# A change to a kernel

A Trainium2 kernel in raw Bass. Each change is traced through the code before it is run; then its result is given, and at the end why.

## The inputs

From the reference program:

~~~python
D_MODEL = 2048
BATCH = 1
SEQ = 512
DEPTH = 1
HG_HEADS = 8
HG_HEAD_DIM = 128
HG_WIDTH = HG_HEADS * HG_HEAD_DIM
ML_HEADS = 4
ML_QK_DIM = 128
ML_V_DIM = 256
ML_QK_WIDTH = ML_HEADS * ML_QK_DIM
ML_V_WIDTH = ML_HEADS * ML_V_DIM
ML_CONV = 4
CHUNK = 64
D_FF = 5632
FFN_CONV = 3
EPS = 1e-6
SPLIT_SIZES = (HG_WIDTH, HG_WIDTH, HG_WIDTH, HG_WIDTH, 2 * ML_QK_WIDTH, ML_V_WIDTH, ML_V_WIDTH, ML_HEADS, ML_HEADS, D_MODEL, D_MODEL)
IN_WIDTH = sum(SPLIT_SIZES)
FG_OFFSET = sum(SPLIT_SIZES[:8])
kernel_name = "hybrid_hgrn2_mlstm_convffn_block"
_drawn_inputs = setup_inputs
def setup_inputs(seed: int = 0) -> dict:
    key = jax.random.key(seed)
    ks = jax.random.split(key, 24)
    f32 = jnp.float32
    def nrm(k, shape, scale):
        return jax.random.normal(k, shape, f32) * scale
    def gains(k, shape):
        return 1.0 + nrm(k, shape, 0.05)
    b_in = nrm(ks[6], (DEPTH, IN_WIDTH), 0.02)
    b_in = b_in.at[:, FG_OFFSET:FG_OFFSET + ML_HEADS].add(jnp.linspace(3.0, 6.0, ML_HEADS, dtype=f32))
    return {
        "x": nrm(ks[0], (BATCH, SEQ, D_MODEL), 1.0),
        "norm_mix_pre": gains(ks[1], (DEPTH, D_MODEL)),
        "norm_mix_post": gains(ks[2], (DEPTH, D_MODEL)),
        "norm_ffn_pre": gains(ks[3], (DEPTH, D_MODEL)),
        "norm_ffn_post": gains(ks[4], (DEPTH, D_MODEL)),
        "w_in": nrm(ks[5], (DEPTH, D_MODEL, IN_WIDTH), D_MODEL ** -0.5),
        "b_in": b_in,
        "hg_lb_logits": nrm(ks[7], (DEPTH + 1, HG_WIDTH), 0.1),
        "hg_norm": gains(ks[8], (DEPTH, HG_WIDTH)),
        "ml_conv_w": nrm(ks[9], (DEPTH, ML_CONV, 2 * ML_QK_WIDTH), ML_CONV ** -0.5),
        "ml_conv_b": nrm(ks[10], (DEPTH, 2 * ML_QK_WIDTH), 0.02),
        "ml_norm": gains(ks[11], (DEPTH, ML_V_WIDTH)),
        "w_up_a": nrm(ks[12], (DEPTH, HG_WIDTH, D_MODEL), HG_WIDTH ** -0.5),
        "w_up_b": nrm(ks[13], (DEPTH, ML_V_WIDTH, D_MODEL), ML_V_WIDTH ** -0.5),
        "w_out": nrm(ks[14], (DEPTH, D_MODEL, D_MODEL), D_MODEL ** -0.5),
        "ffn_w_gate": nrm(ks[15], (DEPTH, D_MODEL, D_FF), D_MODEL ** -0.5),
        "ffn_w_up": nrm(ks[16], (DEPTH, D_MODEL, D_FF), D_MODEL ** -0.5),
        "ffn_conv_w": nrm(ks[17], (DEPTH, FFN_CONV, D_FF), FFN_CONV ** -0.5),
        "ffn_conv_b": nrm(ks[18], (DEPTH, D_FF), 0.02),
        "ffn_w_down": nrm(ks[19], (DEPTH, D_FF, D_MODEL), D_FF ** -0.5),
    }
def setup_inputs(seed=0):
    import zlib
    import numpy as np
    out = dict(_drawn_inputs(seed))
    spreads = {}
    factors = {'hg_lb_logits': 6.629, 'ml_conv_b': 6.63, 'ffn_conv_b': 4.901}
    for name, (base, spread) in spreads.items():
        noise = np.random.default_rng([zlib.crc32(name.encode()), seed]).standard_normal(out[name].shape)
        drawn = base * np.exp(spread * noise) if base else spread * noise
        out[name] = __import__('jax').numpy.asarray(drawn.astype(out[name].dtype))
    for name, factor in factors.items():
        out[name] = (out[name] * factor).astype(out[name].dtype)
    return out
~~~

## The kernel

This version passes the check below. Parts that the changes do not touch are left out, as marked.

~~~python
from contextlib import ExitStack
import concourse.bass as bass
from concourse import mybir
ALU = mybir.AluOpType
ACT = mybir.ActivationFunctionType
AX = mybir.AxisListType
F32 = mybir.dt.float32
F32R = mybir.dt.float32r
ds = bass.ds
P = 128
D = 2048
T = 512
KT = D // P
TT = T // P
CHUNK = 64
HG_H, HG_W = 8, 1024
ML_H, ML_V, ML_W = 4, 256, 1024
# ... lines 18 to 21 left out
SCALE = float(P) ** -0.5
C_Q, C_F, C_I, C_G, C_QK, C_V, C_O, C_IG, C_GA, C_GB = 0, 1024, 2048, 3072, 4096, 5120, 6144, 7168, 7176, 9224
# ... lines 24 to 42 left out
PB = 0
PB_GATES = 56
# ... lines 45 to 52 left out
def build(nc, x, norm_mix_pre, norm_mix_post, norm_ffn_pre, norm_ffn_post, w_in, b_in, hg_lb_logits, hg_norm,
          ml_conv_w, ml_conv_b, ml_norm, w_up_a, w_up_b, w_out, ffn_w_gate, ffn_w_up, ffn_conv_w, ffn_conv_b,
          ffn_w_down, out):
    x_d = x.rearrange("b t d -> (b t) d")
    out_d = out.rearrange("b t d -> (b t) d")
    def ktiles(w):
        return w.rearrange("l (j p) n -> p (l j) n", p=P)
    w_in_d, w_out_d, w_gate_d, w_up_d, w_down_d = map(ktiles, (w_in, w_out, ffn_w_gate, ffn_w_up, ffn_w_down))
    up_a_d, up_b_d = ktiles(w_up_a), ktiles(w_up_b)
    def row_on_all(v, a, n):
        return v[0:1, a:a + n].broadcast_to([P, n])
    gates_d = nc.dram_tensor("merge_gates", (2, KT, P, T), F32).ap()
    with ExitStack() as ctx:
        def sb(name, shape, dt=F32):
            return ctx.enter_context(nc.sbuf_tensor(name, shape, dt))
        def sem(name):
            return ctx.enter_context(nc.semaphore(name))
        h_hi = sb("h_hi", [P, KT, T], F32R)
        h_lo = sb("h_lo", [P, KT, T], F32R)
# ... lines 72 to 75 left out
        ident = sb("ident", [P, P])
        small = sb("small", [P, 264])
# ... lines 78 to 81 left out
        with ExitStack() as over:
            def at(name, kb, dt=F32R):
                return over.enter_context(nc.sbuf_tensor(name, [P, kb * KB], dt))
            yb_hi, ya_hi, ya_lo, _, yb_lo = (at(n, 16) for n in ("yb_hi", "ya_hi", "ya_lo", "gap1", "yb_lo"))
        with ExitStack() as over:
            def at(name, kb, dt=F32R):
                return over.enter_context(nc.sbuf_tensor(name, [P, kb * KB], dt))
# ... lines 89 to 97 stand in the diff
            return arena[:, a:a + n]
        def f32(r):
            return r.bitcast(F32)
        n_x = ar(0, 2 * D).rearrange("p (s d) -> p s d", s=2)
        n_gain = ar(16, D)
# ... lines 103 to 110 stand in the diff
        W8 = HG_H * P
        hg_b, hg_on, hg_e1, hg_e2, hg_e3, hg_at, hg_ke0, hg_ke1, hg_sa, hg_sb = (
            ar(48 + 4 * i, W8) for i in range(10))
        hg_mask = ar(88, T)
        gate_a = ar(90, T)
        vbias_hg = hg_at
# ... lines 117 to 119 left out
        v_ml = ar(64, TT * ML_W).rearrange("p (n c) -> p n c", n=TT)
        row_m, row_r2, row_b, row_a, row_w, row_r3, row_t = (arena[0:ML_H, i * T:(i + 1) * T] for i in range(7))
        ml_k, ml_q, ml_d, ml_kw0, ml_kw1 = (ar(4 + 2 * i, T) for i in range(5))
        ml_sq = ar(4, ML_W)
# ... lines 124 to 129 stand in the diff
        g_y = ar(84, T)
        gate_b = ar(14, T)
        m_gates = ar(48, 8 * T).rearrange("p (s g d t) -> p s g d t", s=2, g=2, d=2)
        m_a = ar(80, T)
        m_b = ar(82, T)
        m_sum = ar(84, 2 * T).rearrange("p (s t) -> p s t", s=2)
        x1 = ar(0, TT * D).rearrange("p (n d) -> p n d", n=TT)
        acc = ar(32, TT * D).rearrange("p (n d) -> p n d", n=TT)
        g_pre2 = ar(32, D)
        x_rows = ar(40, TT * D).rearrange("p (n d) -> p n d", n=TT)
# ... lines 140 to 142 left out
        ff_c = ar(84.5, T)
        ff_v = ar(86.5, T)
        z_gain = raw[:, 0, :]
        z_junk = ar(80, 512)
# ... lines 147 to 155 stand in the diff
        rstd = small[:, 200:208]
        neg_half = small[:, 208:216]
        dec = small[:, 216:232].rearrange("p (h c) -> p h c", c=2)
        den = small[:, 232:240]
# ... lines 160 to 164 left out
        ps = ctx.enter_context(nc.psum_tensor("ps", [P, 8, 512], F32))
# ... lines 166 to 180 left out
        gain_loaded = sem("gain_loaded")
        prm_loaded = sem("prm_loaded")
# ... lines 183 to 187 left out
        ms_ready = sem("ms_ready")
        rstd_ready = sem("rstd_ready")
        xn_ready = sem("xn_ready")
# ... lines 191 to 193 left out
        vg_loaded = sem("vg_loaded")
        gates_done = sem("gates_done")
        vchain = sem("vchain")
        achain = sem("achain")
        tok_done = sem("tok_done")
        tok_evac = sem("tok_evac")
        vb_loaded = sem("vb_loaded")
# ... lines 201 to 207 left out
        a_o, g_sq, v_ms, g_r, v_on, p_ot, a_ot = (sem(n) for n in ("a_o", "g_sq", "v_ms", "g_r", "v_on", "p_ot", "a_ot"))
# ... lines 209 to 212 left out
        r_in, r_rows, r_e, r_cols, r_cols_sb, r_act = (sem(n) for n in ("r_in", "r_rows", "r_e", "r_cols", "r_cols_sb", "r_act"))
# ... lines 214 to 221 left out
        o_evac = sem("o_evac")
        o_sq = sem("o_sq")
        x2_loaded = sem("x2_loaded")
        wg_loaded, wg_split, mem_zero, lb_done, v_dec, v_red = (sem(n) for n in ("wg_loaded", "wg_split", "mem_zero", "lb_done", "v_dec", "v_red"))
        r_ms, r_pow, r_x1, r_x1v, r_sq2, r_ms2, r_pow2 = (sem(n) for n in ("r_ms", "r_pow", "r_x1", "r_x1v", "r_sq2", "r_ms2", "r_pow2"))
        gp_loaded = sem("gp_loaded")
# ... lines 228 to 234 left out
        dn_done = sem("dn_done")
# ... lines 236 to 243 stand in the diff
                sp.wait_ge(lo_ready, u + 1)
                j, n = src.shape[1], src.shape[2]
                sp.dma_start(raw[:, s, :].rearrange("p (j n) -> p j n", j=j), src).then_inc(raw_loaded[s], 16)
                assert j * n == U
            def columns(first, units, w, c0, width=P):
# ... lines 249 to 255 left out
            def load_x(t):
                sp.wait_ge(xn_ready, t + 1)
                sp.dma_start(n_x[:, t % 2, :], x_d[t * P:(t + 1) * P, :]).then_inc(x_loaded[t % 2], 16)
# ... lines 259 to 264 stand in the diff
            load_x(2)
# ... lines 266 to 287 left out
                    load(U_FF + FF_UNITS * i + 2 * FG + d, d % 2, w_down_d[:, ds(FG * i, FG), 512 * d:512 * d + 512])
# ... lines 289 to 296 stand in the diff
        @block.tensor
        def _(pe):
            pe.sem_inc(unit_done, RING)
# ... lines 300 to 302 left out
            def split_ready(u, part):
                if part == 0:
                    pe.wait_ge(hi_ready, u + 1)
                else:
                    pe.wait_ge(lo_ready, u + 1 + RING)
            def cm_unit(u, n, s, k_hi=h_hi, k_lo=h_lo):
# ... lines 309 to 315 left out
                for j in range(KT):
                    last = pe.matmul(ps[:, 6 + s, :], w[1][:, j, :], k_hi[:, j, :], start=False, stop=(j == KT - 1))
# ... lines 318 to 354 left out
            def first_units(n, q):
# ... lines 356 to 359 left out
                tok = slice(n * P, n * P + P)
# ... lines 361 to 372 left out
            for q in (2, 3):
                split_ready(q, 0)
                split_ready(q, 1)
                tm_products(0, q % 2, h_hi, h_lo, 4 * q, 4, False, q == 3, None, tok_done)
            pe.wait_ge(h_lo_ready, 4 + 16)
            pe.wait_ge(prm_loaded, 16 * 11)
            pe.transpose(ps[:, 4, 0:128], prow[:, 0, :], ident[:, :])
# ... lines 380 to 395 stand in the diff
            qd, ki, ke = heads(hg_e1), heads(hg_e2), heads(hg_e3)
            at_, ke0, ke1, sa, sb_, on = map(heads, (hg_at, hg_ke0, hg_ke1, hg_sa, hg_sb, hg_on))
            with pe.Fori(0, TT) as i:
# ... lines 399 to 418 left out
                for h in range(HG_H):
                    mm = pe.matmul(hO_[0:CHUNK, h, :], qd[:, h, 0:CHUNK], sa[:, h, :], start=False, stop=False,
                                   skip_group_check=True)
# ... lines 422 to 427 left out
                for h in range(HG_H):
                    mm = pe.matmul(hO_[CHUNK:P, h, :], qd[:, h, CHUNK:P], sb_[:, h, :], start=False, stop=True,
                                   skip_group_check=True)
# ... lines 431 to 433 left out
                for h in range(HG_H):
                    mm = pe.transpose(hT_[:, h, :], on[:, h, :], ident[:, :])
                mm.then_inc(p_ot, 1)
# ... lines 437 to 448 stand in the diff
                    pe.wait_ge(r_e, 3)
                    for n in range(TT):
                        for k, row in enumerate((row_a, row_w, row_r3)):
# ... lines 452 to 460 left out
            with pe.Fori(0, TT) as i:
# ... lines 462 to 498 left out
                for h in range(ML_H):
                    pe.matmul(mX[:, h, :], kw1[:, h, :], v_ml[:, ds(i, 1), h * ML_V:(h + 1) * ML_V], start=True, stop=True)
                    pe.matmul(ps[:, 3, UN1(h)], kw1[:, h, :], ones_col[:, 0:1], start=False, stop=False,
                              skip_group_check=True)
                for h in range(ML_H):
                    pe.matmul(mN[CHUNK:P, h, :], qst[:, h, CHUNK:P], cb[:, h, :], start=False, stop=True,
                              skip_group_check=True)
# ... lines 506 to 517 left out
            with pe.Fori(0, 4) as i:
                for h in range(2):
                    pe.wait_ge(up_evac, 2 * i + h + 1)
                    for s, (y_h, y_l) in enumerate(((ya_hi, ya_lo), (yb_hi, yb_lo))):
                        if s == 1:
                            pe.wait_ge(y_lo, 1 + 16)
                            pe.wait_ge(cm_evac, N_O + NU_O + 2)
                        u = U_UP + 4 * i + 2 * h + s
                        split_ready(u, 0)
                        split_ready(u, 1)
                        w = [t[:, s, :].rearrange("p (j n) -> p j n", j=8) for t in (w_hi, w_lo)]
                        for d in range(2):
                            for a, (wk, yk) in enumerate(((0, y_h), (0, y_l), (1, y_h))):
                                for j in range(8):
                                    mm = pe.matmul(ps[:, 4 * h + 2 * s + d, :], w[wk][:, j, d * P:(d + 1) * P], yk[:, j, :],
                                                   start=(a == 0 and j == 0), stop=(a == 2 and j == 7))
                        mm.then_inc(unit_done, 1)
            pe.wait_ge(up_evac, 2 + 7)
            with pe.Fori(0, 4) as i:
                tm_block(U_OUT + 4 * i, o_evac, 4 * i, o_tok_done, lambda q: pe.wait_ge(m_lo, 1 + 4 * (q + 1)))
            def first_hidden(n, s):
# ... lines 539 to 543 left out
                tok = slice(n * 2 * P, (n + 1) * 2 * P)
# ... lines 545 to 597 left out
        def _(act):
# ... lines 599 to 611 left out
            for t in range(TT):
                act.wait_ge(x_loaded[t % 2], 16 * (t // 2) + 16)
                act.wait_ge(ms_ready, t + 1)
# ... lines 615 to 618 left out
            un_i = units_of(U_I, 4)
            for i in range(2):
# ... lines 621 to 629 stand in the diff
            def columns(first, units, evac):
                un = units_of(first, 2)
                with act.Fori(0, units // 2) as i:
# ... lines 633 to 641 left out
            def into(dst, func, col):
                def evac(m, bank, s):
# ... lines 644 to 653 stand in the diff
                act.wait_ge(v_scan, i + 1)
                act.wait_ge(p_o1, i + 1)
                act.activation(hg_e1, hg_b, ACT.Exp).then_inc(a_exp, 1)
                act.activation(hg_e2, hg_b, ACT.Exp, scale=-1.0).then_inc(a_exp, 1)
                act.wait_ge(v_d3, i + 1)
                act.activation(hg_e3, hg_e3, ACT.Exp).then_inc(a_exp, 1)
            def gate_unit(i, k, u0, n0, tmp, which):
                m = 4 * i + k
                act.wait_ge(unit_done, u0 + m + 1 + RING)
                act.wait_ge(gate_stored, 16 * (KT * which + m) + 16)
                act.activation(tmp, ps[:, 6 + k % 2, :], ACT.Sigmoid,
                               bias=prm[:, ds(PB_GATES + KT * which + m, 1)]).then_inc(cm_evac, 1)
# ... lines 666 to 698 left out
            def gating(func, col, y_part, n0):
                def evac(h, bank, s):
                    act.wait_ge(y_mul, n0 + h + 1)
                    act.activation(g_act[:, s, :], bank, func, bias=prm[:, ds(col + h, 1)]).then_inc(cm_evac, 1)
                    act.wait_ge(y_mul, n0 + h + 3)
                    act.copy(y_part[:, ds(h, 1), :].rearrange("p a t -> p (a t)"), g_y).then_inc(y_hi, 1)
                return evac
            columns(U_G, NU_G, gating(ACT.Silu, 24, ya_hi, 0))
            def evac_qk(m, bank, s):
                act.wait_ge(qk_conv_s, m + 1)
# ... lines 709 to 719 stand in the diff
                            act.activation(row, row, ACT.Exp, scale=sign).then_inc(r_e, 1)
            def ml_prep(i):
                act.wait_ge(b_p1, i + 1)
                act.wait_ge(b_ms, i + 1)
                act.activation(heads(ml_k, ML_H), qk_all[:, ML_H:2 * ML_H, ds(i * P, P)], ACT.Copy,
                               scale=SCALE).then_inc(b_kst, 1)
            ml_prep(0)
            un_gb = units_of(U_GB, 4)
            def ml_step(i, last):
                split_hi(*un_gb(i, 1))
                act.wait_ge(b_d, i + 1)
                act.activation(ml_d, ml_d, ACT.Exp, scale=-1.0).then_inc(b_dx, 1)
# ... lines 732 to 788 left out
            x1_square(3)
            turned_hi(TT + 2, t_banks)
            turned_hi(TT + 3, t_banks)
            un_ff = units_of(U_FF, FF_UNITS)
            def mlp_step(i, first=False, last=False):
                u0 = U_FF + FF_UNITS * i
                for f in range(FG):
                    bank = (4, 6, 0, 2)[f]
# ... lines 797 to 800 left out
                    act.copy(ff_pad[:, 0, 2:2 + T], ps[:, bank, :]).then_inc(ff_gate, 1)
# ... lines 802 to 805 left out
                    act.copy(act_hi[:, f, :], ff_v).then_inc(ff_hi, 1)
                for d in range(4):
                    if not (last and d == 3):
                        split_hi(*un_ff(i, 2 * FG + d + 1))
                    if last:
                        for n in range(TT):
                            act.wait_ge(dn_evac, 16 + 16 * i + 4 * d + n + 1)
                            if d or n:
                                act.wait_ge(z_sq, 4 * d + n)
                            act.activation(z_junk, acc[:, n, 512 * d:512 * d + 512], ACT.Square,
                                           accum_out=ss[:, 4 * n + d:4 * n + d + 1]).then_inc(z_sq, 1)
            mlp_step(0, first=True)
            with act.Fori(1, FF_STEPS - 1) as i:
                mlp_step(i)
            mlp_step(FF_STEPS - 1, last=True)
        @block.gpsimd
        def _(pool):
            pool.memset(ident[:, :], 0.0).then_inc(consts, 1)
            pool.memset(neg_half, -0.5).then_inc(mem_zero, 1)
            pool.wait_ge(consts, 1)
            pool.affine_select(out=ident[:, :], in_=ident[:, :], compare_op=ALU.not_equal, fill=1.0, base=0,
# ... lines 827 to 830 left out
            rows = [(0, PB, tile_rows(b_in[:, 0:C_IG])), (0, PB_GATES, tile_rows(b_in[:, C_GA:C_GA + 2 * D])),
                    (0, PLB, tile_rows(hg_lb_logits)), (0, PHG, tile_rows(hg_norm)), (0, PML, tile_rows(ml_norm)),
# ... lines 833 to 844 stand in the diff
            pool.wait_ge(mem_zero, 1)
            with pool.Fori(0, 2) as i:
                for s in range(2):
# ... lines 848 to 854 stand in the diff
            pool.wait_ge(consts_v, 1)
# ... lines 856 to 858 left out
            for i in range(TT):
                pool.wait_ge(a_at, 2 * i + 2)
                pool.affine_select(out=heads(hg_at), in_=heads(hg_at), compare_op=ALU.is_ge, fill=0.0, base=0,
# ... lines 862 to 867 stand in the diff
            for i in range(TT):
# ... lines 869 to 874 left out
                power(4).then_inc(b_r, 1)
            pool.wait_ge(gate_stored, 16 + 16 * 2 * KT)
# ... lines 877 to 882 left out
                                       .rearrange("d p t -> p d t")).then_inc(mg_loaded[s], 16)
            pool.wait_ge(mg_used, 2 + 8)
            pool.wait_ge(m_lo, 1 + KT)
            pool.dma_start(g_post, row_on_all(norm_mix_post, 0, D)).then_inc(gp_loaded, 16)
            pool.dma_start(g_pre2, row_on_all(norm_ffn_pre, 0, D)).then_inc(gp_loaded, 16)
            pool.dma_start(x_rows, x_d.rearrange("(n p) d -> p n d", p=P)).then_inc(x2_loaded, 16)
            for what, n in (("mix", 0), ("mix", 1), ("x1", 0), ("mix", 2), ("mix", 3), ("x1", 1), ("x1", 2), ("x1", 3)):
                if what == "mix":
                    pool.wait_ge(r_ms, n + 1)
                    power(1, n).then_inc(r_pow, 1)
                else:
                    pool.wait_ge(ms_ready, 1 + TT + n + 1)
                    power(1, 4 + n).then_inc(rstd_ready, 1)
            pool.wait_ge(sq_done, 2 * TT)
            pool.memset(ff_pad[:, 0, 0:2], 0.0).then_inc(z_free, 1)
# ... lines 898 to 903 stand in the diff
                          (y_mul, 2), (y_lo, 1), (qk_conv_s, 1), (b_ms, 1), (b_h, 1), (mg_used, 2), (up_evac, 2),
                          (ff_conv, 1), (dn_evac, 16)):
                dve.sem_inc(s_, n)
            def split_lo(u, rnd, s):
                dve.wait_ge(hi_ready, u + 1)
                dve.tensor_tensor(w_lo[:, s, :], raw[:, s, :], f32(w_hi[:, s, :]), ALU.subtract).then_inc(lo_ready, 1)
            made = [0]
            def then(ins):
                made[0] += 1
                ins.then_inc(vchain, 1)
                dve.wait_ge(vchain, made[0])
# ... lines 915 to 924 left out
            def turned_lo(t, banks):
                n = t % TT
                for g in range(4):
                    dve.wait_ge(h_hi_ready, 4 * t + g + 1)
                    rows, tok = slice(4 * g, 4 * g + 4), slice(n * P, (n + 1) * P)
# ... lines 930 to 940 left out
            def columns(first, units, work):
# ... lines 942 to 949 left out
            def f_affine(h, s, i):
                dve.wait_ge(cm_evac, N_F + h + 3)
                dve.tensor_scalar(flat(f_all, h), flat(f_all, h), omlb[:, ds(h, 1)], lb[:, ds(h, 1)], ALU.mult,
                                  ALU.add).then_inc(f_ready, 1)
            def v_block(i, first, v_all, bias, b0, between=None, q0=0):
# ... lines 955 to 959 left out
                for n in range(TT):
# ... lines 961 to 963 left out
                        dve.wait_ge(unit_done, first + 4 * i + 4 + RING)
# ... lines 965 to 974 stand in the diff
                    then(dve.tensor_tensor(lb_t[:, 0:8], prm[:, PLB:PLB + 8], prm[:, PLB + 8:PLB + 16], ALU.max))
# ... lines 976 to 982 stand in the diff
                    then(dve.tensor_scalar(omlb, lb, -1.0, 1.0, ALU.mult, ALU.add))
# ... lines 984 to 1000 stand in the diff
                dve.wait_ge(a_ln, i + 1)
                dve.tensor_tensor_scan(hg_b[:, 0:T], hg_mask, hg_e3[:, 0:T], 0.0, ALU.mult, ALU.add)
                dve.tensor_tensor_scan(hg_b[:, T:2 * T], hg_mask, hg_e3[:, T:2 * T], 0.0, ALU.mult,
                                       ALU.add).then_inc(v_scan, 1)
                dve.wait_ge(v_scan, i + 1)
                dve.tensor_tensor(chunks(hg_e3), chunks(hg_b)[:, :, CHUNK - 1:CHUNK].broadcast_to([P, 2 * HG_H, CHUNK]),
                                  chunks(hg_b), ALU.subtract).then_inc(v_d3, 1)
# ... lines 1008 to 1032 left out
            def hg_state(new, old, c, update):
                for h in range(HG_H):
                    ins = dve.scalar_tensor_tensor(out=heads(new)[:, h, :], in0=heads(old)[:, h, :], scalar=dec[:, h, c:c + 1],
# ... lines 1036 to 1073 left out
            def qk_conv_tile(m, s, i):
                dve.wait_ge(cm_evac, N_QK + m + 3)
                dve.wait_ge(qk_ready, m + 1)
                dve.tensor_scalar(qk_conv, qk_pre[:, 3:3 + T], prm[:, ds(PCW + 24 + m, 1)], prm[:, ds(PCB + m, 1)],
                                  ALU.mult, ALU.add).then_inc(v_conv, 1)
                for n, k in enumerate((2, 1, 0)):
                    dve.wait_ge(v_conv, 3 * m + n + 1)
                    dve.scalar_tensor_tensor(out=qk_conv, in0=qk_pre[:, k:k + T], scalar=prm[:, ds(PCW + 8 * k + m, 1)],
# ... lines 1082 to 1087 stand in the diff
                span, end = slice(c * CHUNK, (c + 1) * CHUNK), slice((c + 1) * CHUNK - 1, (c + 1) * CHUNK)
                then(dve.tensor_tensor_scan(row_m[:, span], row_a[:, span], row_a[:, span], m_prev[:, c:c + 1], ALU.max,
                                            ALU.max))
                then(dve.tensor_tensor(m_prev[:, c + 1:c + 2], row_b[:, end], row_m[:, end], ALU.add))
            def rows_step(q):
# ... lines 1093 to 1104 stand in the diff
                    dve.tensor_tensor(chunks(row_w), chunks(row_a), chunks(row_m)[:, :, CHUNK - 1:CHUNK]
                                      .broadcast_to([ML_H, NC, CHUNK]), ALU.subtract)
                    dve.tensor_tensor(row_r3, row_b, row_m, ALU.add).then_inc(r_act, 1)
# ... lines 1108 to 1111 left out
            dve.wait_ge(vb_loaded, 32)
# ... lines 1113 to 1122 left out
            def ml_state(new, old, c, n_old, n_new, un0):
# ... lines 1124 to 1126 left out
                for h in range(ML_H):
                    ins = dve.scalar_tensor_tensor(out=nstate[:, n_new + h:n_new + h + 1], in0=nstate[:, n_old + h:n_old + h + 1],
# ... lines 1129 to 1131 left out
            def ml_step(i, last):
# ... lines 1133 to 1141 left out
                for c in range(2):
                    a, b = c * CHUNK, (c + 1) * CHUNK
                    ins = dve.tensor_tensor(kq[c][a:b, :, :], mKT[a:b, :, :],
# ... lines 1145 to 1180 left out
            def merge(i, j, s):
# ... lines 1182 to 1185 left out
                for d in range(2):
# ... lines 1187 to 1196 left out
                    dve.tensor_tensor(flat(h_lo, 2 * j + d), m_sum[:, d, :], f32(flat(h_hi, 2 * j + d)),
                                      ALU.subtract).then_inc(m_lo, 1)
# ... lines 1199 to 1204 left out
            def out_evac(i, n):
                dve.wait_ge(o_sq, 4 * i + n + 1)
                dve.tensor_tensor(x1[:, n, ds(512 * i, 512)], ps[:, n, :], g_post[:, ds(512 * i, 512)], ALU.mult)\
                    .then_inc(o_evac, 1)
            with dve.Fori(0, 3) as i:
                for q in range(4):
                    split_lo(*un_out(i, q + 1))
                dve.wait_ge(gp_loaded, 32)
                for n in range(TT):
                    out_evac(i, n)
            for q in range(4):
                split_lo(*un_out(3, q + 1))
            def mix_ms(n):
                out_evac(3, n)
                then(dve.tensor_reduce(ms[:, n:n + 1], ss[:, 4 * n:4 * n + 4], AX.X, ALU.add))
                dve.tensor_scalar(ms[:, n:n + 1], ms[:, n:n + 1], 1.0 / D, EPS, ALU.mult, ALU.add).then_inc(r_ms, 1)
            def x1_rows(n):
                dve.wait_ge(r_pow, n + 1)
                dve.wait_ge(o_evac, 4 + 12 + n + 1)
                dve.scalar_tensor_tensor(out=x1[:, n, :], in0=x1[:, n, :], scalar=rstd[:, n:n + 1], in1=x_rows[:, n, :],
                                         op0=ALU.mult, op1=ALU.add).then_inc(r_x1, 1)
            def x1_norm(n):
                row_ms(TT + n, ss2[:, n:n + 1], 4 + n)
                row_scale(TT + n, x1[:, n, :], g_pre2, x_rows[:, n, :], 4 + n)
            t_banks = (6, 7, 0, 1)
            dve.wait_ge(x2_loaded, 16)
            mix_ms(0)
            x1_rows(0)
            mix_ms(1)
            x1_norm(0)
# ... lines 1235 to 1248 left out
            def mlp_step(i, first=False, last=False):
# ... lines 1250 to 1271 left out
                for d in range(4):
# ... lines 1273 to 1275 left out
                    for n in range(TT):
# ... lines 1277 to 1280 left out
                        part = acc[:, n, 512 * d:512 * d + 512]
                        if first:
                            dve.tensor_copy(part, ps[:, b0 + n, :]).then_inc(dn_evac, 1)
                        else:
# ... lines 1285 to 1293 stand in the diff
                    dve.wait_ge(gf_loaded, 16)
                    part = acc[:, n, 512 * d:512 * d + 512]
                    dve.tensor_tensor(part, part, z_gain[:, 512 * d:512 * d + 512], ALU.mult).then_inc(z_y, 1)
            def final_rows(n):
                dve.wait_ge(z_sq, 12 + n + 1)
                then(dve.tensor_reduce(ms[:, n:n + 1], ss[:, 4 * n:4 * n + 4], AX.X, ALU.add))
                dve.tensor_scalar(ms[:, n:n + 1], ms[:, n:n + 1], 1.0 / D, EPS, ALU.mult, ALU.add).then_inc(z_ms, 1)
# ... lines 1301 to 1310 stand in the diff
            with dve.Fori(1, FF_STEPS - 1) as i:
# ... lines 1312 to 1333 left out
~~~

## The check

Each version is built for the chip and then run in the instruction-level simulator with its race detector on. The run must end, and the outputs must be finite and agree with the reference within bounds. A version can fail by a data race, a semaphore race, a deadlock, NaN or inf, wrong values, a read of memory that it has not written, or a refusal by the build. The simulator fills memory that was never written with NaN and refuses most reads of bytes that still belong to an earlier tile. The race detector takes semaphore waits and drains, with what follows from them, as order. Queue order serves between TensorE's matmuls and transposes, except in the row-tile case below; on another engine it does not order a compute instruction's write after an earlier compute instruction's read, whatever the distance. It also counts as data races, when nothing orders them, two engines on one PSUM bank and 32-partition quadrant, reads included; two matmuls from different row tiles of one tiling mode into one bank and quadrant; and two Pool instructions in which different Q7 cores both read or both write the same 16 partitions, the cores being counted from each operand's start partition. A wait on an engine's compute instruction covers its earlier compute instructions. Most reads of SBUF or PSUM bytes last written under another tensor's name are refused, padding included.

## Change 1, to the kernel above

~~~diff
--- before.py
+++ after.py
@@ -89,9 +89,9 @@
             at("gap2", 64)
             act_hi, act_lo = at("act_hi", 8), at("act_lo", 8)
         ctx.enter_context(nc.sbuf_tensor("arena_keep", [P, ARENA], F32))
-        act_hi_flat, act_lo_flat = act_hi, act_lo
         def tiles(t):
             return t[:, :].rearrange("p (j t) -> p j t", t=T)
+        yb_lo_flat = yb_lo
         ya_hi, ya_lo, yb_hi, yb_lo, act_hi, act_lo = map(tiles, (ya_hi, ya_lo, yb_hi, yb_lo, act_hi, act_lo))
         def ar(kb, n):
             a = int(kb * KB)
@@ -103,8 +103,6 @@
         n_xn = ar(24, 2 * D).rearrange("p (s d) -> p s d", s=2)
         n_junk = ar(40, D)
         prow = ar(48, 3 * P).rearrange("p (s c) -> p s c", s=3)
-        wg_raw = ar(56, KT * 8).rearrange("p (j n) -> p j n", n=8)
-        wg_hi, wg_lo = (t[:, 0:KT * 8].rearrange("p (j n) -> p j n", n=8) for t in (act_hi_flat, act_lo_flat))
         q_all = ar(0, HG_H * T).rearrange("p (h t) -> p h t", h=HG_H)
         f_all = ar(16, HG_H * T).rearrange("p (h t) -> p h t", h=HG_H)
         v_hg = ar(32, TT * HG_W).rearrange("p (n c) -> p n c", n=TT)
@@ -124,6 +122,9 @@
         ml_ca, ml_cb, ml_h = (ar(80 + 4 * i, ML_W) for i in range(3))
         mask_row = arena[0:ML_H, 14 * KB:14 * KB + T]
         vbias_ml = ml_h
+        wg_raw = ar(48, KT * P).rearrange("p (j n) -> p j n", j=KT)
+        wg_hi, wg_lo = (yb_lo_flat[:, s * KT * P:(s + 1) * KT * P].rearrange("p (j n) -> p j n", j=KT) for s in range(2))
+        COLS_WG = ((0, 32, 0), (32, 32, ML_H), (64, 64, 2 * ML_H))
         qk_pre = ar(80, T + 3)
         qk_conv = ar(83, T)
         g_act = ar(80, 2 * T).rearrange("p (s t) -> p s t", s=2)
@@ -147,9 +148,7 @@
         lb = small[:, 0:8]
         omlb = small[:, 8:16]
         lb_t = small[:, 16:40]
-        G = small[:, 40:72].rearrange("p (n c) -> p n c", n=TT)
-        gbias = small[:, 72:80]
-        gl = small[:, 80:128].rearrange("p (k n c) -> p k n c", k=3, n=TT)
+        gbias = small[:, 72:73]
         cols = small[:, 128:176].rearrange("p (n k c) -> p n k c", n=TT, k=3)
         ss = small[:, 176:192]
         ms = small[:, 192:200]
@@ -236,8 +235,12 @@
         dn_evac = sem("dn_evac")
         gf_loaded = sem("gf_loaded")
         z_sq, z_ms, z_r, z_y, z_o, z_st = (sem(n) for n in ("z_sq", "z_ms", "z_r", "z_y", "z_o", "z_st"))
-        z_free = sem("z_free")
+        z_free, z_o0 = sem("z_free"), sem("z_o0")
         block = ctx.enter_context(nc.Block())
+        def final_half(engine, n, half, done):
+            part = slice(half * D // 2, (half + 1) * D // 2)
+            engine.scalar_tensor_tensor(out=acc[:, n, part], in0=acc[:, n, part], scalar=rstd[:, n:n + 1],
+                                        in1=x1[:, n, part], op0=ALU.mult, op1=ALU.add).then_inc(done, 1)
         @block.sync
         def _(sp):
             def load(u, s, src):
@@ -259,6 +262,7 @@
             def load_i(i, q):
                 load(U_I + 4 * i + q, q % 2, w_in_d[:, 4 * q:4 * q + 4, C_I + 512 * i:C_I + 512 * i + 512])
             load_x(0)
+            sp.dma_start(n_gain, row_on_all(norm_mix_pre, 0, D)).then_inc(gain_loaded, 16)
             load_i(0, 0)
             load_x(1)
             load_i(0, 1)
@@ -289,8 +293,8 @@
             sp.wait_ge(lo_ready, UNITS - 1 + RING)
             sp.dma_start(z_gain, row_on_all(norm_ffn_post, 0, D)).then_inc(gf_loaded, 16)
             for n in range(TT):
-                for a in range(2):
-                    sp.wait_ge(z_o, 2 * n + a + 1)
+                for a, done in ((1, z_o), (0, z_o0)):
+                    sp.wait_ge(done, n + 1)
                     sp.dma_start(out_d[n * P:(n + 1) * P, a * D // 2:(a + 1) * D // 2],
                                  acc[:, n, a * D // 2:(a + 1) * D // 2]).then_inc(z_st, 16)
             sp.wait_ge(z_st, 16 * 2 * TT)
@@ -380,16 +384,6 @@
             pe.transpose(ps[:, 4, 128:248], prow[0:120, 1, :], ident[0:120, 0:120])
             pe.transpose(ps[:, 4, 256:344], prow[0:88, 2, :], ident[0:88, 0:88]).then_inc(prm_turned, 1)
             tm_block(U_I + 4, tok_evac, 4, tok_done)
-            wg = (wg_hi, wg_lo)
-            pe.wait_ge(wg_split, 1)
-            for n in range(TT):
-                tok = slice(n * P, n * P + P)
-                for j in range(KT):
-                    for a, b in ((h_hi, 0), (h_hi, 1), (h_lo, 0)):
-                        mm = pe.matmul(ps[:, 4, 8 * n:8 * n + 8], a[:, j, tok], wg[b][:, j, :],
-                                       start=(n == 0 and j == 0 and a is h_hi and b == 0), stop=(j == KT - 1 and a is h_lo),
-                                       skip_group_check=True)
-            mm.then_inc(gates_done, 1)
             cm_phase(U_F, N_F, NU_F)
             cm_phase(U_Q, N_Q, NU_Q)
             pe.wait_ge(tok_evac, 4 + 8)
@@ -437,12 +431,12 @@
                 unit(3)
             cm_phase(U_G, N_G, NU_G)
             cm_phase(U_QK, N_QK, NU_QK)
-            pe.wait_ge(r_in, 1)
+            pe.wait_ge(wg_split, 1)
             pe.wait_ge(a_ot, TT + 1)
-            for k in range(2):
-                for n in range(TT):
-                    mm = pe.transpose(ps[0:ML_H, 4 + k, n * P:(n + 1) * P], gl[:, k, n, :], ident[:, :])
-            mm.then_inc(r_rows, 1)
+            for k, (a, b) in enumerate(((wg_hi, h_hi), (wg_hi, h_lo), (wg_lo, h_hi))):
+                for j in range(KT):
+                    mm = pe.matmul(ps[:, 4, :], a[:, j, :], b[:, j, :], start=(k == 0 and j == 0), stop=(k == 2 and j == KT - 1))
+            mm.then_inc(gates_done, 1)
             tm_block(U_V, tok_evac, 8, tok_done)
             def cols_of_rows(q):
                 if q == 1:
@@ -621,9 +615,6 @@
                 for q in range(4):
                     if i or q:
                         split_hi(*un_i(i, q + 1))
-                    if (i, q) == (1, 0):
-                        act.wait_ge(wg_loaded, 16)
-                        act.copy(wg_hi, wg_raw).then_inc(achain, 1)
                     if (i, q) == (1, 2):
                         act.wait_ge(prm_ready, 2)
                         act.activation(lb_t[:, 8:24], lb_t[:, 8:24], ACT.Exp).then_inc(achain, 1)
@@ -644,10 +635,6 @@
                     act.activation(dst[:, ds(m, 1), :], bank, func, bias=prm[:, ds(col + m, 1)]).then_inc(cm_evac, 1)
                 return evac
             columns(U_F, NU_F, into(f_all, ACT.Sigmoid, 8))
-            act.wait_ge(r_act, 1)
-            act.activation(gl[:, 2, :, :], gl[:, 2, :, :], ACT.Exp).then_inc(achain, 1)
-            act.wait_ge(achain, 3)
-            act.activation(gl[:, 2, :, :], gl[:, 2, :, :], ACT.Ln, bias=1.0).then_inc(achain, 1)
             def hg_prep(i):
                 act.wait_ge(p_att, i + 1)
                 act.activation(heads(hg_e3), f_all[:, :, ds(i * P, P)], ACT.Ln).then_inc(a_ln, 1)
@@ -709,11 +696,18 @@
                 act.activation(qk_pre[:, 3:3 + T], bank, ACT.Identity, bias=prm[:, ds(32 + m, 1)]).then_inc(cm_evac, 1)
                 act.wait_ge(qk_conv_s, m + 2)
                 act.activation(qk_all[:, ds(m, 1), :].rearrange("p a t -> p (a t)"), qk_conv, ACT.Silu).then_inc(qk_ready, 1)
+            act.wait_ge(wg_loaded, 16 * len(COLS_WG))
+            act.copy(wg_hi, wg_raw).then_inc(achain, 1)
             columns(U_QK, NU_QK, evac_qk)
             un_v = units_of(U_V, 4)
             for i in range(2):
                 for q in range(4):
                     split_hi(*un_v(i, q + 1))
+                    if (i, q) == (0, 0):
+                        act.wait_ge(r_act, 1)
+                        act.activation(row_w, row_w, ACT.Exp).then_inc(achain, 1)
+                        act.wait_ge(achain, 3)
+                        act.activation(row_w, row_w, ACT.Ln, bias=1.0).then_inc(achain, 1)
                     if (i, q) == (1, 0):
                         act.wait_ge(r_act, 2)
                         for row, sign in ((row_r2, 1.0), (row_w, 1.0), (row_r3, -1.0)):
@@ -833,12 +827,11 @@
                     (0, PCB, tile_rows(ml_conv_b)), (1, PCW - 128, ml_conv_w.rearrange("l k (n p) -> (l k n) p", p=P)),
                     (1, PFB - 128, tile_rows(ffn_conv_b)), (1, PFW0 - 128, taps[0, :, :]), (2, 0, taps[1, :, :]),
                     (2, FT, taps[2, :, :])]
-            pool.dma_start(n_gain, row_on_all(norm_mix_pre, 0, D)).then_inc(gain_loaded, 16)
             for t, r0, src in rows:
                 pool.dma_start(prow[r0:r0 + src.shape[0], t, :], src).then_inc(prm_loaded, 16)
-            with nc.allow_non_contiguous_dma(reason="8 columns of the gates"):
-                pool.dma_start(wg_raw, w_in_d[:, :, C_IG:C_IG + 8]).then_inc(wg_loaded, 16)
-            pool.dma_start(gbias, row_on_all(b_in, C_IG, 8)).then_inc(vg_loaded, 16)
+            for k in range(2):
+                pool.dma_start(gbias[32 * k:32 * k + ML_H, :], b_in[0, C_IG + ML_H * k:C_IG + ML_H * (k + 1)].unsqueeze(1))\
+                    .then_inc(vg_loaded, 16)
             pool.dma_start(vbias_hg, row_on_all(b_in, C_I, HG_W)).then_inc(vb_loaded, 16)
             def power(n, a=0):
                 return pool.tensor_tensor(rstd[:, a:a + n], ms[:, a:a + n], neg_half[:, 0:n], ALU.pow)
@@ -848,7 +841,6 @@
                     pool.wait_ge(ms_ready, 2 * i + s + 2)
                     pool.wait_ge(xn_ready, 2 * i + s + 2)
                     power(1).then_inc(rstd_ready, 1)
-            pool.wait_ge(gates_done, 1)
             pool.memset(hg_ke0, 0.0)
             pool.memset(hg_ke1, 0.0)
             pool.memset(hg_mask, 1.0).then_inc(consts_v, 1)
@@ -862,6 +854,10 @@
                                    pattern=[[0, HG_H], [1, P]], channel_multiplier=-1).then_inc(g_sel, 1)
                 pool.wait_ge(v_ms, i + 2)
                 power(8).then_inc(g_r, 1)
+            pool.wait_ge(p_ot, TT)
+            with nc.allow_non_contiguous_dma(reason="few columns of the gates"):
+                for a, n, c in COLS_WG:
+                    pool.dma_start(wg_raw[:, :, a:a + n], w_in_d[:, :, C_IG + c:C_IG + c + n]).then_inc(wg_loaded, 16)
             pool.wait_ge(y_lo, 1 + 8)
             pool.wait_ge(gate_stored, 16 + 16 * KT)
             pool.dma_start(vbias_ml, row_on_all(b_in, C_V, ML_W)).then_inc(vb_loaded, 16)
@@ -898,6 +894,9 @@
             for n in range(TT):
                 pool.wait_ge(z_ms, n + 1)
                 power(1, n).then_inc(z_r, 1)
+                pool.wait_ge(z_r, n + 1)
+                pool.wait_ge(z_y, 8)
+                final_half(pool, n, 0, z_o0)
         @block.vector
         def _(dve):
             for s_, n in ((lo_ready, RING), (xn_ready, 2), (h_lo_ready, 4), (tok_evac, 4), (ms_ready, 1), (v_ms, 1),
@@ -965,10 +964,7 @@
                     dve.tensor_tensor(v_all[:, n, ds(512 * i, 512)], ps[:, n, :], bias[:, ds(512 * i, 512)],
                                       ALU.add).then_inc(tok_evac, 1)
             def parameters(q):
-                if q == 0:
-                    dve.wait_ge(achain, 1)
-                    dve.tensor_tensor(wg_lo, wg_raw, f32(wg_hi), ALU.subtract).then_inc(wg_split, 1)
-                elif q == 1:
+                if q == 1:
                     dve.wait_ge(prm_turned, 1)
                     then(dve.tensor_copy(prm[:, 0:248], ps[:, 4, 0:248]))
                     dve.tensor_copy(prm[:, 256:344], ps[:, 4, 256:344]).then_inc(prm_ready, 1)
@@ -976,7 +972,7 @@
                     then(dve.tensor_tensor(lb_t[:, 8:16], prm[:, PLB:PLB + 8], lb_t[:, 0:8], ALU.subtract))
                     dve.tensor_tensor(lb_t[:, 16:24], prm[:, PLB + 8:PLB + 16], lb_t[:, 0:8], ALU.subtract).then_inc(prm_ready, 1)
                 elif q == 3:
-                    dve.wait_ge(achain, 2)
+                    dve.wait_ge(achain, 1)
                     then(dve.tensor_tensor(lb_t[:, 0:8], lb_t[:, 8:16], lb_t[:, 16:24], ALU.add))
                     then(dve.reciprocal(lb_t[:, 0:8], lb_t[:, 0:8]))
                     then(dve.tensor_tensor(lb, lb_t[:, 8:16], lb_t[:, 0:8], ALU.mult))
@@ -984,17 +980,7 @@
             dve.wait_ge(vb_loaded, 16)
             v_block(0, U_I, v_hg, vbias_hg, 0, q0=1)
             v_block(1, U_I, v_hg, vbias_hg, 0, parameters)
-            dve.wait_ge(gates_done, 1)
-            dve.wait_ge(vg_loaded, 16)
-            then(dve.tensor_tensor(G, ps[:, 4, 0:32].rearrange("p (n c) -> p n c", n=TT),
-                                   gbias.unsqueeze(1).broadcast_to([P, TT, 8]), ALU.add))
-            then(dve.tensor_scalar(gl[:, 1, :, :], G[:, :, 4:8], -1.0, None, ALU.mult))
-            dve.tensor_tensor(gl[:, 2, :, :], G[:, :, 4:8], gl[:, 1, :, :], ALU.min).then_inc(r_act, 1)
-            dve.tensor_copy(gl[:, 0, :, :], G[:, :, 0:4])
             columns(U_F, NU_F, f_affine)
-            dve.wait_ge(achain, 4)
-            then(dve.tensor_scalar(gl[:, 1, :, :], G[:, :, 4:8], 0.0, None, ALU.min))
-            dve.tensor_tensor(gl[:, 1, :, :], gl[:, 1, :, :], gl[:, 2, :, :], ALU.subtract).then_inc(r_in, 1)
             def chunks(t):
                 return t.rearrange("p (c k) -> p c k", k=CHUNK)
             def hg_prep_b(i):
@@ -1082,6 +1068,8 @@
                                              in1=qk_conv, op0=ALU.mult, op1=ALU.add)\
                         .then_inc(qk_conv_s if k == 0 else v_conv, 1)
             dve.sem_inc(qk_ready, 1)
+            dve.wait_ge(achain, 2)
+            dve.tensor_tensor(wg_lo, wg_raw, f32(wg_hi), ALU.subtract).then_inc(wg_split, 1)
             columns(U_QK, NU_QK, qk_conv_tile)
             NC = T // CHUNK
             def rows_max(c):
@@ -1093,12 +1081,21 @@
                 if q == 0:
                     then(dve.memset(mask_row, 1.0))
                     then(dve.memset(chunks(mask_row)[:, :, 0:1], 0.0))
-                    dve.wait_ge(r_rows, 1)
-                    then(dve.tensor_tensor_scan(row_b, mask_row, ps[0:ML_H, 5, :], 0.0, ALU.mult, ALU.add))
-                    then(dve.tensor_tensor(row_a, ps[0:ML_H, 4, :], row_b, ALU.subtract))
-                elif q in (1, 2):
-                    for c in range(NC // 2):
-                        rows_max((q - 1) * NC // 2 + c)
+                    dve.wait_ge(gates_done, 1)
+                    dve.wait_ge(vg_loaded, 32)
+                    then(dve.tensor_scalar(row_a, ps[0:ML_H, 4, :], gbias[0:ML_H, :], None, ALU.add))
+                    then(dve.tensor_scalar(row_t, ps[32:32 + ML_H, 4, :], gbias[32:32 + ML_H, :], None, ALU.add))
+                    dve.scalar_tensor_tensor(out=row_w, in0=row_t, scalar=-1.0, in1=row_t, op0=ALU.mult,
+                                             op1=ALU.min).then_inc(r_act, 1)
+                elif q == 1:
+                    dve.wait_ge(achain, 4)
+                    then(dve.scalar_tensor_tensor(out=row_t, in0=row_t, scalar=0.0, in1=row_w, op0=ALU.min,
+                                                  op1=ALU.subtract))
+                    then(dve.tensor_tensor_scan(row_b, mask_row, row_t, 0.0, ALU.mult, ALU.add))
+                    then(dve.tensor_tensor(row_a, row_a, row_b, ALU.subtract))
+                elif q == 2:
+                    for c in range(NC):
+                        rows_max(c)
                 else:
                     dve.tensor_tensor(chunks(row_r2), m_prev[:, 0:NC].unsqueeze(2).broadcast_to([ML_H, NC, CHUNK]),
                                       chunks(row_m), ALU.subtract)
@@ -1285,9 +1282,11 @@
                             dve.tensor_tensor(part, part, ps[:, b0 + n, :], ALU.add).then_inc(dn_evac, 1)
                         if last and d == 3 and n:
                             final_rows(n - 1)
+                    if last and d == 1:
+                        final_gain(0)
                     if last and d == 2:
-                        for k in range(3):
-                            final_gain(k)
+                        final_gain(1)
+                        final_gain(2)
             def final_gain(d, tiles=range(TT)):
                 for n in tiles:
                     dve.wait_ge(z_sq, 4 * d + n + 1)
@@ -1301,10 +1300,7 @@
                 final_gain(3, (n,))
                 dve.wait_ge(z_r, n + 1)
                 dve.wait_ge(z_y, 12 + n + 1)
-                for a in range(2):
-                    half = slice(a * D // 2, (a + 1) * D // 2)
-                    dve.scalar_tensor_tensor(out=acc[:, n, half], in0=acc[:, n, half], scalar=rstd[:, n:n + 1],
-                                             in1=x1[:, n, half], op0=ALU.mult, op1=ALU.add).then_inc(z_o, 1)
+                final_half(dve, n, 1, z_o)
             dve.wait_ge(z_free, 1)
             mlp_step(0, first=True)
             dve.wait_ge(dn_evac, 16 * 2)
~~~

### Trace

1. Hunks in order.
- SBUF names: `act_hi_flat`/`act_lo_flat` go, `yb_lo_flat` comes.
- Views: the 8-column `wg_raw`, `wg_hi`, `wg_lo` go. `wg_raw` becomes `ar(48, KT * P)`, `wg_hi/lo` halves of `yb_lo`, with `COLS_WG`.
- `small`: `G` and `gl` go, `gbias` becomes column 72.
- New semaphore `z_o0` and helper `final_half`.
- SP: issues the `n_gain` DMA; output stores wait on `z_o` and `z_o0`.
- PE: early gate matmuls go; 48 matmuls into bank 4 replace the `gl` transposes.
- ACT: `wg_hi` copy moves before `U_QK`; Exp/Ln now on `row_w`.
- Pool: two `gbias` DMAs, three `wg_raw` DMAs after `p_ot`; `gates_done` wait goes; half of the final rows.
- DVE: `wg_lo` moves before `U_QK`; `rows_step` rewritten; `final_gain(0)` at d == 1; one final half.

2. Weight columns. `COLS_WG` fills columns 0..31 from 7168, 32..63 from 7172 and 64..127 from 7176..7239. That is all 128 columns, inside the input width. Input gates fall on output partitions 0..3, forget gates on 32..35. `wg_raw` is 16 x 128 = 2048 elements, 8 KiB, so arena 48..56. `yb_lo` has 16 KiB, 4096 elements, which two 2048-element halves fill exactly. `yb_lo_flat` is taken before `map(tiles, ...)` rebinds the name, so it is flat.

3. Does the `wg_raw` DMA overwrite live data? Arena 48..56 is `hg_b` and `hg_on`. Pool waits `p_ot` TT, incremented by the fourth trip's transposes of `on`, the last reader of `hg_on`. `hg_b` feeds `hg_e1..e3`, whose consumers lead to `on`. The intermediate waits are partly left out, but the printed dependence is upstream. ACT waits 16 * 3 = 48 on `wg_loaded`, the full count the Trainium skill requires in its DMA page, before the copy.

4. Could `qk_all` share 48..64, since its definition is left out? ACT writes tile 0 only after `qk_conv_s` >= 2. It starts at 1, so this needs the first `qk_conv_tile`, behind the `wg_lo` subtraction on DVE. A wait on that engine's compute instruction covers its earlier compute instructions, so even the worst placement is ordered.

5. `yb_lo` may lie over the arena: five 16 KiB pieces, with the arena kept afterward. Its range would be 64..80, where `hg_e3`, `hg_at`, `hg_ke0`, `hg_ke1` and later `v_ml` live. ACT copies after the `U_G` columns, whose PE units come after every HGRN product; DVE likewise. `v_ml` is written after `U_V` products, which follow the gate matmuls on PE, so that wait covers their reads. `wg_*` is written and read under the name `yb_lo`; `v_ml` is rewritten by `v_block` before its reads. Later `yb_lo` writes come after DVE has passed `gates_done`. Closed by those orders.

6. Does Pool's `memset(hg_ke0)` need the removed `gates_done` wait? The old `wg_lo` in `act_lo` could share its bytes. Nothing in the printed early phase now uses 72..80: `prow` is at 48..49.5, `vbias_hg` 68..72, norm buffers below 48. The wait has lost its purpose.

7. `achain`. ACT: lb Exp gives 1, `wg_hi` copy 2, `row_w` Exp 3, Ln 4. DVE waits 1 at `parameters(3)`, 2 before `wg_lo`, 4 in `rows_step(1)`; ACT waits 3 between Exp and Ln. All agree. `prm_ready`, which the lb Exp waits on, is independent of the removed q == 0 branch.

8. Gate matmuls. PE waits `wg_split`, then `a_ot` TT + 1, so bank 4 has been evacuated. The products are hi*hi, hi*lo, lo*hi with start only at (0, 0) and stop at (2, 15), 512 fp32 in one bank. Earlier only quadrant 0 of bank 4 was written here; now all four are. Could another engine still be reading the others? The `U_G` and `U_QK` phases have passed since the HGRN reads, ordered through ACT and DVE evacuation. Next, `cols_of_rows` waits `r_e` 3, later than DVE's reads in `rows_step(0)`.

9. Is the row chain deadlocked? The call site of `rows_step` is left out. With the pattern of `parameters`, ACT splits unit (0,1) and waits `r_act` 1; DVE splits its low part and runs `rows_step(0)`, needing `gates_done`, which PE reaches without any V unit. DVE q == 1 then needs `achain` 4, now reachable. q == 3 raises `r_act` to 2, which ACT awaits at (1, 0). The printed counts show no cycle.

10. Row arithmetic. `row_t` = f plus bias, `row_w` = min(-f, f) = -|f|; Exp and Ln with bias 1 give log(1 + e^-|f|). `row_t` = min(f, 0) - `row_w` is logsigmoid. `row_b` scans it with `mask_row`, `row_a` subtracts it, then all eight `rows_max` run in chunk order. Each DVE dependence uses `then`; the ACT crossing uses `r_act` and `achain`. The rewrite of `row_w` in q == 3 follows both reads. `mask_row` shares 14..16 with `gate_b`, but its scan precedes the `r_e` chain before the ML steps.

11. Is the read at partition 32 legal? `ps[32:36]` and `gbias[32:36]` both start in quadrant 1, output in quadrant 0; one PSUM tensor input and one pointer scalar. The Vector page models differing quadrants as a hold; its hang needs two SBUF tensor inputs, absent here. `vg_loaded` 32 covers both four-partition loads, which write exactly the rows read. The `gbias` DMA has a one-element last dimension outside `allow_non_contiguous_dma`; step 1 makes it look contiguous, but the builder's rule is not printed. This leaves some risk.

12. `n_gain` on SP: a [128, 2048] load with full increment 16 on the same `gain_loaded`; only the issuer changes.

13. `final_gain(0)` at d == 1 waits `gf_loaded`. SP's DMA into `raw` slot 0 needs `lo_ready` UNITS - 1 + RING, hence the split of the d = 2 unit. ACT splits unit d + 1 during d; DVE's matching lines are left out, but the same position satisfies this at d == 1. ACT's d = 0 squares need only earlier `dn_evac`, so `z_sq` 4 arrives. `z_y` then goes 4, 8, 12, 13..16.

14. Final halves. Pool waits `z_r` n + 1 for its own `rstd`, and `z_y` 8, meaning the gains for d = 0 and 1 on all tiles, columns 0..1023. DVE updates 1024..2047. ACT's remaining squares and DVE's d = 2, 3 work are in the upper half, so nothing overlaps. SBUF operands only, legal memory for Pool; the Trainium skill does not list `scalar_tensor_tensor` for it. Pool operands all start at partition 0, so cores match. SP waits `z_o` and `z_o0` at n + 1 separately, totalling eight stores and 128 on `z_st`.

15. No fault follows from the printed lines. The riskiest access is the `yb_lo` reuse for the split gate weights with `wg_raw` at 48..56. It is closed by `pool.wait_ge(p_ot, TT)`, the `qk_conv_s` wait, and gate matmuls preceding `tm_block(U_V, ...)`. Residual risks are the small bias DMA and the Pool instruction at build. The forecast is a pass.

Verdict before the run: it passes the check (chance of passing: 80 in 100).

### Result

The version was refused by the build.

~~~text
ValueError: I-7081: Engine Pool is invalid for TensorScalarPtr instruction. Must be DVE. A scalar_tensor_tensor runs only on the Vector engine (DVE), and the compiler refuses the program. Use nc.vector.scalar_tensor_tensor
  line 1327, in kernel: build(nc, *args)
  line 815, in build: @block.gpsimd
  line 899, in _: final_half(pool, n, 0, z_o0)
  line 242, in final_half: engine.scalar_tensor_tensor(out=acc[:, n, part], in0=acc[:, n, part], scalar=rstd[:, n:n + 1],
~~~

## Trying a fix

Step 14 found this place: it notes that `scalar_tensor_tensor` is not listed for Pool. The message refuses exactly that: `final_half(pool, n, 0, z_o0)` at line 899 builds a TensorScalarPtr on engine Pool. The repair needs two `tensor_tensor` instructions, a form Pool's `power` already uses, with a wait between them.

~~~diff
--- before.py
+++ after.py
@@ -295,5 +295,5 @@
             for n in range(TT):
                 for a, done in ((1, z_o), (0, z_o0)):
-                    sp.wait_ge(done, n + 1)
+                    sp.wait_ge(done, (2 - a) * (n + 1))
                     sp.dma_start(out_d[n * P:(n + 1) * P, a * D // 2:(a + 1) * D // 2],
                                  acc[:, n, a * D // 2:(a + 1) * D // 2]).then_inc(z_st, 16)
@@ -897,5 +897,8 @@
                 pool.wait_ge(z_r, n + 1)
                 pool.wait_ge(z_y, 8)
-                final_half(pool, n, 0, z_o0)
+                low = acc[:, n, 0:D // 2]
+                pool.tensor_tensor(low, low, rstd[:, n:n + 1].broadcast_to([P, D // 2]), ALU.mult).then_inc(z_o0, 1)
+                pool.wait_ge(z_o0, 2 * n + 1)
+                pool.tensor_tensor(low, low, x1[:, n, 0:D // 2], ALU.add).then_inc(z_o0, 1)
         @block.vector
         def _(dve):
~~~

Pool keeps the lower half, as a broadcast multiply and an add. `z_o0` reads 2n + 1 after the multiply and 2n + 2 after the add; SP waits 2n + 2 for a = 0 and still n + 1 for a = 1. No memory is added. The small bias DMAs were traced before line 899, so the builder took their calls. The remaining risk is a fault in the DVE block or the reused weight buffers, which this refusal hid. A pass is more likely than not. Chance of passing: 77 in 100.

The patched version passed the check.

The run confirms that Pool takes both `tensor_tensor` forms and that the counts on `z_o0` hold; the patched version was not run on a chip. The patch cures the fault and gives up no part of the change: Pool still computes columns 0 to 1023. "The repair needs two `tensor_tensor` instructions" is too strong, since ScalarE's `activation` with a per-partition `scale` could do the multiply. No other printed Pool line needs mending.

## Why change 1 failed

The build decides this case by opcode and engine: a `scalar_tensor_tensor` belongs to the Vector engine alone, whatever its operands. The rule comes from the build's message. Shapes, semaphores and schedule play no part. Before the change both halves of the final update were issued by `dve`, and Pool's printed arithmetic in this tail was `power`, so no line there could meet the rule.

On a chip. The build refuses this version, so no program exists and nothing reaches a chip.

The trace in hindsight. Step 14 reached the right line and left its doubt about the opcode unsettled. It wrote "SBUF operands only, legal memory for Pool" and went on to core mapping and semaphore counts. Legal memory does not make a legal opcode. Step 15 forecast a pass and named "the Pool instruction at build" only as a residual risk.

The printed kernel gave a warning, though not the rule itself: every earlier printed `scalar_tensor_tensor` is issued by `dve`, while Pool's printed compute is `memset`, `affine_select` and `tensor_tensor`. The call with `pool` was the first of its kind there and deserved more weight than the data-order questions.

Step 6 was also incomplete. It cleared only 72 to 80 KiB for the two `hg_ke` memsets, while the removed `gates_done` wait also stood before `pool.memset(hg_mask, 1.0)` at `ar(88, T)`. The patched version leaves that place as it is and passes, so the gap was in the argument and not in the code.

To carry over. When a change passes an engine as an argument or moves an instruction to Pool, check the instruction itself on that engine as well as its operands. A `scalar_tensor_tensor` must stay on the Vector engine, while a `tensor_tensor` multiply or add with all its operands float32, in SBUF and starting at partition 0 can go to Pool.
